# A change to a kernel

A Trainium2 kernel in raw Bass. Each change is traced through the code before it is run; then its result is given, and at the end why.

## The inputs

From the reference program:

~~~python
D_MODEL = 1024
BATCH = 1
SEQ = 256
DEPTH = 2
DEC_BATCH = 1
DEC_SEQ = 64
PAST_LEN = 512
CHUNK = 64
POOL_WINDOWS = (2, 4, 8, 16)
N_POOL_GROUPS = len(POOL_WINDOWS)
POOL_GW = D_MODEL // N_POOL_GROUPS
POOL_BUF = max(POOL_WINDOWS) - 1
WINDOW = 128
N_BACK = WINDOW // CHUNK
HEAD_DIM = 64
N_HEADS = D_MODEL // HEAD_DIM
N_KV_HEADS = 4
GROUP = N_HEADS // N_KV_HEADS
D_FF = 7 * D_MODEL // 2
N_EXPERTS = 8
TOP_K = 2
PLE_DIM = 256
EPS = 1e-6
N_A = DEPTH // 2
N_B = DEPTH - N_A
N_DENSE = (DEPTH + 1) // 2
N_MOE = DEPTH // 2
NEG = -1e30
kernel_name = 'yoco_pool_swa_sink_stream_step'
_drawn_inputs = setup_inputs
def setup_inputs(seed: int = 0) -> dict:
    key = jax.random.key(seed)
    ks = iter(jax.random.split(key, 40))
    f32 = jnp.float32
    def nrm(shape, scale=1.0):
        return jax.random.normal(next(ks), shape, f32) * scale
    kv_buf = _kv_buf_len()
    kvw = N_KV_HEADS * HEAD_DIM
    qw = N_HEADS * HEAD_DIM
    return {
        'x_prompt': nrm((BATCH, SEQ, D_MODEL)),
        'x_sample': nrm((DEC_BATCH, DEC_SEQ, D_MODEL)),
        'state_pool': nrm((N_A, DEC_BATCH, POOL_BUF, D_MODEL)),
        'cache_k': nrm((DEC_BATCH, kv_buf, N_KV_HEADS, HEAD_DIM)),
        'cache_v': nrm((DEC_BATCH, kv_buf, N_KV_HEADS, HEAD_DIM)),
        'p_prompt': nrm((DEPTH, BATCH, SEQ, PLE_DIM)),
        'p_sample': nrm((DEPTH, DEC_BATCH, DEC_SEQ, PLE_DIM)),
        'g_mix': 1.0 + nrm((DEPTH, D_MODEL), 0.05),
        'g_ffn': 1.0 + nrm((DEPTH, D_MODEL), 0.05),
        'g_ple': 1.0 + nrm((DEPTH, D_MODEL), 0.05),
        'g_kv': 1.0 + nrm((D_MODEL,), 0.05),
        'g_final': 1.0 + nrm((D_MODEL,), 0.05),
        'w_pool': nrm((N_A, N_POOL_GROUPS, POOL_GW, POOL_GW), POOL_GW ** -0.5),
        'pool_scale': 1.0 + nrm((N_A, D_MODEL), 0.1),
        'w_q': nrm((N_B, D_MODEL, qw), D_MODEL ** -0.5),
        'b_q': nrm((N_B, qw), 0.02),
        'w_k': nrm((D_MODEL, kvw), D_MODEL ** -0.5),
        'b_k': nrm((kvw,), 0.02),
        'w_v': nrm((D_MODEL, kvw), D_MODEL ** -0.5),
        'b_v': nrm((kvw,), 0.02),
        'w_o': nrm((N_B, qw, D_MODEL), qw ** -0.5),
        'sinks': nrm((N_B, N_HEADS), 0.5),
        'w1_dense': nrm((N_DENSE, D_MODEL, D_FF), D_MODEL ** -0.5),
        'w3_dense': nrm((N_DENSE, D_MODEL, D_FF), D_MODEL ** -0.5),
        'w2_dense': nrm((N_DENSE, D_FF, D_MODEL), D_FF ** -0.5),
        'w_router': nrm((N_MOE, D_MODEL, N_EXPERTS), D_MODEL ** -0.5),
        'b_router': nrm((N_MOE, N_EXPERTS), 0.01),
        'w1_moe': nrm((N_MOE, N_EXPERTS, D_MODEL, D_FF), D_MODEL ** -0.5),
        'w3_moe': nrm((N_MOE, N_EXPERTS, D_MODEL, D_FF), D_MODEL ** -0.5),
        'w2_moe': nrm((N_MOE, N_EXPERTS, D_FF, D_MODEL), D_FF ** -0.5),
        'w_ple_proj': nrm((DEPTH, PLE_DIM, D_MODEL), PLE_DIM ** -0.5),
        'w_ple_gate': nrm((DEPTH, D_MODEL, D_MODEL), D_MODEL ** -0.5),
    }
def setup_inputs(seed=0):
    import zlib
    import numpy as np
    out = dict(_drawn_inputs(seed))
    spreads = {}
    factors = {'g_ple': 2.957, 'b_q': 8.0, 'b_k': 3.053, 'sinks': 34.518, 'b_router': 4.858, 'b_v': 2.674}
    for name, (base, spread) in spreads.items():
        noise = np.random.default_rng([zlib.crc32(name.encode()), seed]).standard_normal(out[name].shape)
        drawn = base * np.exp(spread * noise) if base else spread * noise
        out[name] = __import__('jax').numpy.asarray(drawn.astype(out[name].dtype))
    for name, factor in factors.items():
        out[name] = (out[name] * factor).astype(out[name].dtype)
    return out
~~~

## The kernel

This version passes the check below. Parts that the changes do not touch are left out, as marked.

~~~python
import concourse.bass as bass
from concourse import mybir
from contextlib import ExitStack
F32 = mybir.dt.float32
F32R = mybir.dt.float32r
BF16 = mybir.dt.bfloat16
I32 = mybir.dt.int32
U32 = mybir.dt.uint32
ALU = mybir.AluOpType
ACT = mybir.ActivationFunctionType
AX = mybir.AxisListType
P = 128
D, TP, TS = 1024, 256, 64
T = TP + TS
KC = D // P
FF = 3584
FC = FF // P
NE = 8
HIST = 15
PADP, PADS = HIST, HIST + TP + HIST
LCAT = PADS + TS
# ... lines 22 to 24 left out
G_MIX0, G_FFN0, G_PLE0, G_KV, G_MIX1, G_FFN1, G_PLE1, G_FIN, POOL_SC, B_Q, B_K, B_V = range(12)
NVEC = 12
UNIT, NRAW, NSPL = 2048, 6, 3
Q_POOL = 0
Q_UP = 1
NUP = FF // 256
Q_DOWN = Q_UP + 2 * NUP
Q_PROJ = Q_DOWN + NUP
Q_GATE = Q_PROJ + 1
Q_K, Q_V = Q_GATE + 4, Q_GATE + 5
Q_Q = Q_V + 1
Q_O = Q_Q + 4
Q_MOE = Q_O + 4
# ... lines 38 to 40 left out
    SEQ += [("g", _b), ("u", _b), ("d", _b - 1)]
SEQ += [("d", NBK - 1)]
NU = 2 * len(SEQ)
POS = {s: 2 * n for n, s in enumerate(SEQ)}
QBANK = (0, 2, 6, 4)
PVBANK = (7, 4)
assert NU % NRAW == 0 and NU % NSPL == 0 and NRAW % NSPL == 0
RND = NU // NRAW
def build(nc, A):
    ctx = ExitStack()
    with ctx:
        def sb(name, shape, dt=F32):
            return ctx.enter_context(nc.sbuf_tensor("s_" + name, shape, dt))
        def sem(name):
            return ctx.enter_context(nc.semaphore(name))
        PS = ctx.enter_context(nc.psum_tensor("PS", [P, 8, 512], F32))
# ... lines 57 to 60 left out
        G = sb("G", [P, FC * T])
        xT = sb("xT", [P, KC, T])
        hT = sb("hT", [P, KC, T])
        sq = sb("sq", [P, KC * T])
        pT = sb("pT", [P, 2 * T])
# ... lines 66 to 71 stand in the diff
        tri = sb("tri", [P, P])
        identb = sb("identb", [P, P], BF16)
        mask = sb("mask", [P, 384], BF16)
        iota_i = sb("iota_i", [P, 16], I32)
        inv = sb("inv", [P, 16])
        iota = sb("iota", [P, T])
        wr = sb("wr", [P, KC, NE])
        rows = sb("rows", [1, NE])
        sinks = sb("sinks", [P, 40])
        st = sb("st", [P, 50])
        lg = sb("lg", [P, 3, NE])
# ... lines 83 to 98 left out
        Ah3, Al3 = view(Ah, 0, KC * T, KC), view(Al, 0, KC * T, KC)
        pAh, pAl = view(Ah, KC * T, 2 * T, 2), view(Al, KC * T, 2 * T, 2)
        L8 = KC * LCAT
        hcat, sA, sB = view(G, 0, L8, KC), view(G, L8, L8, KC), view(G, 2 * L8, L8, KC)
# ... lines 103 to 116 left out
        hrow = view(G, m0, 3 * D, 3)
        sgm, gum = view(G, 0, 1024, 2), view(G, 1024, 1024, 2)
        Pm = view(G, 2048, 384, 3)
        xgh, xgl = view(Ah, 0, KC * P, KC), view(Al, 0, KC * P, KC)
        gth, gtl = view(Ah, 1024, 1024, 8), view(Al, 1024, 1024, 8)
        ysh, ysl = view(Ah, 2048, 1024), view(Al, 2048, 1024)
        x_loaded, vec_loaded, small_loaded, hist_loaded, p_loaded, cache_loaded = (sem(n) for n in (
            "x_loaded", "vec_loaded", "small_loaded", "hist_loaded", "p_loaded", "cache_loaded"))
        raw_loaded = [sem(f"raw_loaded{s}") for s in range(NRAW)]
# ... lines 126 to 131 stand in the diff
        ph_ready, pl_ready = sem("ph_ready"), sem("pl_ready")
        silu_done, gu_ready, gh_ready, gl_ready = sem("silu_done"), sem("gu_ready"), sem("gh_ready"), sem("gl_ready")
        eple_ready, sig_ready = sem("eple_ready"), sem("sig_ready")
        k_ready, vT_ready, vt_done, v_ready, q_ready = (sem(n) for n in ("k_ready", "vT_ready", "vt_done", "v_ready", "q_ready"))
        score_done, max_ready, exp_done, p_ready = sem("score_done"), sem("max_ready"), sem("exp_done"), sem("p_ready")
        pT_done, pT_ready, pv_done, oh_ready, ol_ready = sem("pT_done"), sem("pT_ready"), sem("pv_done"), sem("oh_ready"), sem("ol_ready")
        lg_done, top_ready, gexp_ready, sel_ready, pos_done, routed = (sem(n) for n in (
            "lg_done", "top_ready", "gexp_ready", "sel_ready", "pos_done", "routed"))
        hrow_done, hrow_ready = sem("hrow_done"), sem("hrow_ready")
        msilu_done, gum_ready, t_done, th_ready, tl_ready = (sem(n) for n in ("msilu_done", "gum_ready", "t_done", "th_ready", "tl_ready"))
        P_ready, gath_done, xh_ready, xl_ready, slots_done, si_ready, PT_ready = (sem(n) for n in (
            "P_ready", "gath_done", "xh_ready", "xl_ready", "slots_done", "si_ready", "PT_ready"))
        scat_done, y_added, yh_ready, yl_ready, stepped = (sem(n) for n in ("scat_done", "y_added", "yh_ready", "yl_ready", "stepped"))
        block = ctx.enter_context(nc.Block())
        @block.sync
        def _(sp):
            def load(q, src, k, r=0):
                if q >= NRAW:
                    sp.wait_ge(lo_ready, r * NRAW + (q - NRAW + 1))
                if not isinstance(r, int):
                    sp.sem_inc(slots_freed, 1)
                sp.dma_start(raw[:, q % NRAW, :].rearrange("p (k n) -> p k n", k=k), src).then_inc(raw_loaded[q % NRAW], 16)
            def columns(w, u):
                return w[:, 256 * u:256 * u + 256].rearrange("(k p) n -> p k n", p=P)
            def expert(e, n, r=0):
                kind, b = SEQ[n // 2]
                one, h = bass.ds(e, 1), n % 2
                if kind == "d":
                    a = 512 * b + 256 * h
                    load(Q_MOE + n, A["w2_moe"][one, a:a + 256, :].rearrange("a (f p) n -> p (a f) n", p=P), 2, r)
                else:
                    w = A["w1_moe" if kind == "g" else "w3_moe"]
                    load(Q_MOE + n, w[one, 512 * h:512 * h + 512, 512 * b:512 * b + 512].rearrange("a (k p) n -> p (a k) n", p=P), 4, r)
            def embedding(layer, q, r=0):
# ... lines 166 to 173 stand in the diff
            w13 = [A[w].rearrange("(k p) n -> p k n", p=P) for w in ("w1_dense", "w3_dense")]
            with sp.Fori(0, 3) as i:
                for n in range(5, 11):
                    load(Q_UP + n, w13[n % 2][:, :, bass.ds(i * 768 + 256 * (n // 2), 256)], KC, i)
            for n in range(23, 2 * NUP):
# ... lines 179 to 188 left out
            sp.wait_ge(pl_ready, 1)
            sp.dma_start(pT[:, :].rearrange("p (k t) -> p k t", k=2), A["pT"][1].rearrange("(k p) t -> p k t", p=P)).then_inc(p_loaded, 16)
# ... lines 191 to 193 left out
            sp.wait_ge(k_ready, 2)
            sp.wait_ge(v_ready, 2)
            sp.wait_ge(cache_loaded, 32)
            sp.dma_start(A["kT_prompt"].rearrange("(a p) t -> p a t", p=P), kTt[:, :, TP - 128:TP]).then_inc(kv_stored, 16)
            sp.dma_start(A["kT_sample"].rearrange("(a p) t -> p a t", p=P), kTt[:, :, TP + 64:TP + 192]).then_inc(kv_stored, 16)
            sp.dma_start(A["v_prompt"], vv[:, 1, :]).then_inc(kv_stored, 16)
            sp.dma_start(A["v_sample"][0:64], vv[64:128, 3, :]).then_inc(kv_stored, 16)
            sp.dma_start(A["v_sample"][64:128], vv[0:64, 2, :]).then_inc(kv_stored, 16)
            for n in range(NRAW):
                expert(0, n)
            sp.wait_ge(routed, 1)
# ... lines 205 to 225 left out
        def _(pool):
# ... lines 227 to 229 left out
            pool.dma_start(hcat[:, :, PADS - HIST:PADS], A["histT"].rearrange("(k p) t -> p k t", p=P)).then_inc(hist_loaded, 16)
            pool.iota(iota_i[:, :], pattern=[[1, 16]], base=1, channel_multiplier=0).then_inc(consts, 1)
            pool.iota(iota[:, :], pattern=[[1, T]], base=0, channel_multiplier=0,
                      allow_small_or_imprecise_dtypes=True).then_inc(consts, 1)
            pool.iota(tg[:, :, 0], pattern=[[P, 3]], base=0, channel_multiplier=1,
                      allow_small_or_imprecise_dtypes=True).then_inc(consts, 1)
            pool.wait_ge(consts, 5)
            pool.affine_select(out=ident[:, :], in_=ones[:, :], compare_op=ALU.is_equal, fill=0.0, base=0,
                               pattern=[[-1, P]], channel_multiplier=1).then_inc(consts, 1)
            pool.affine_select(out=tri[:, :], in_=ones[:, :], compare_op=ALU.is_gt, fill=0.0, base=0,
                               pattern=[[1, P]], channel_multiplier=-1).then_inc(consts, 1)
            pool.memset(mask[:, :], 0.0).then_inc(consts, 1)
            pool.wait_ge(consts, 8)
            pool.tensor_copy(identb[:, :], ident[:, :]).then_inc(consts, 1)
            pool.wait_ge(consts, 9)
            pool.memset(mask[0:64, 192:256], NEG).then_inc(consts, 1)
            pool.wait_ge(consts, 10)
            pool.memset(mask[64:128, 0:64], NEG).then_inc(consts, 1)
            pool.wait_ge(consts, 11)
            pool.memset(mask[0:64, 320:384], NEG).then_inc(consts, 1)
            pool.wait_ge(hcat_ready, 16)
            for name, a in (("poolT_prompt", PADP + TP - HIST), ("poolT_sample", PADS + TS - HIST)):
                pool.dma_start(A[name].rearrange("(k p) t -> p k t", p=P), hcat[:, :, a:a + HIST]).then_inc(pool_stored, 16)
        NCONST = 12
        @block.scalar
        def _(act):
            act.dma_start(rows[0:1, :], A["rows"]).then_inc(small_loaded, 16)
            act.dma_start(sinks[:, :], A["sinks"]).then_inc(small_loaded, 16)
            act.dma_start(wr[:, :, :], A["w_router"].rearrange("(k p) n -> p k n", p=P)).then_inc(small_loaded, 16)
            act.dma_start(pT[:, :].rearrange("p (k t) -> p k t", k=2), A["pT"][0].rearrange("(k p) t -> p k t", p=P)).then_inc(p_loaded, 16)
            act.sem_inc(silu_done, 2)
            def hi(q, r=0):
                act.wait_ge(raw_loaded[q % NRAW], r * 16 + 16 * (q // NRAW + 1))
# ... lines 263 to 268 stand in the diff
                    nc.scalar.activation(sq3[:, c, :], xT[:, c, :], ACT.Square).then_inc(sq_ready, 1)
            def root(k):
                act.wait_ge(stat_done, k + 1)
                nc.scalar.activation(std[:, :], PS[:, 7, 0:T], ACT.Sqrt, bias=eps[:, :], scale=1.0 / D).then_inc(std_ready, 1)
            def high_h(s):
# ... lines 274 to 293 stand in the diff
                for f in range(2):
                    nc.scalar.activation(sg[:, f, :], PS[:, f, 0:T], ACT.Silu).then_inc(silu_done, 1)
            def high_gu(d, src):
                o = GUOFF[d % 3]
                nc.scalar.activation(view(Ah, o, 2 * T), src, ACT.Copy).then_inc(gh_ready, 1)
# ... lines 299 to 309 left out
            act.wait_ge(gu_ready, 2 * NUP + 2)
            act.wait_ge(unit_done, Q_DOWN)
            high_gu(1, G[:, 2 * T:4 * T])
            with act.Fori(0, 2) as i:
                for d in range(2, 8):
                    act.wait_ge(unit_done, i * 6 + (Q_DOWN + d - 2))
                    high_gu(d, G[:, bass.ds(i * (12 * T) + 2 * T * d, 2 * T)])
# ... lines 317 to 322 stand in the diff
            def gate_phase(layer, k, s, q, r, ahead):
                squares(k, 0, KC)
# ... lines 325 to 364 stand in the diff
                b0, o = 2 * (j % 2), 25 * (j % 2)
                neg, acc = st[:, o + 5:o + 10], st[:, o + 15:o + 20]
                act.wait_ge(max_ready, j + 1)
                if j >= 2:
                    act.wait_ge(pT_done, 2 * j - 2)
                for h in range(2):
                    nc.scalar.activation(pp[:, b0 + h, 0:256], PS[:, b0 + h, 0:256], ACT.Exp, scale=0.125,
                                         bias=neg[:, h:h + 1], accum_out=acc[:, h:h + 1])
                    nc.scalar.activation(pp[:, b0 + h, 256:384], PS[:, b0 + h, 256:384], ACT.Exp, scale=0.125,
                                         bias=neg[:, 2 + h:3 + h], accum_out=acc[:, 2 + h:3 + h])
                nc.scalar.activation(psm[:, j % 2, 0:192].rearrange("p (b n) -> p b n", b=2), PS[:, b0:b0 + 2, 384:480], ACT.Exp,
                                     scale=0.125, bias=neg[:, 4:5], accum_out=acc[:, 4:5])
                nc.scalar.activation(st[:, o + 20:o + 25], st[:, o + 10:o + 15], ACT.Exp).then_inc(exp_done, 1)
# ... lines 378 to 383 stand in the diff
            exps(0)
            exps(1)
            query(3)
            for j in range(KC):
# ... lines 388 to 392 left out
                    act.wait_ge(pT_done, 2 * j + n + 1)
                    nc.scalar.activation(pTr[:, 2 * (j % 2) + n, :], PS[:, 5 + n, :], ACT.Copy).then_inc(pT_ready, 1)
# ... lines 395 to 407 stand in the diff
                r = TS if t == 2 else P
                nc.scalar.activation(hrow[0:r, t, 512 * half:512 * half + 512], PS[0:r, 2 + n % 4, :], ACT.Copy).then_inc(hrow_ready, 1)
# ... lines 410 to 416 left out
            with act.Fori(0, m * NE + NE) as i:
# ... lines 418 to 420 left out
                for n in range(NU):
                    kind, b = SEQ[n // 2]
                    if n % 2 and kind == "g":
                        act.wait_ge(unit_done, i * NU + (Q_MOE + n + 1))
                        nc.scalar.activation(sgm[:, b % 2, :], PS[:, 2 + 2 * (b % 2), :], ACT.Silu).then_inc(msilu_done, 1)
# ... lines 426 to 431 left out
                    if n == NU - 1:
                        act.wait_ge(unit_done, i * NU + (Q_MOE + NU))
                        for hf in range(2):
                            nc.scalar.activation(ysh[:, 512 * hf:512 * hf + 512], PS[:, 6 + hf, :], ACT.Copy,
                                                 scale=si[:, 1:2]).then_inc(yh_ready, 1)
# ... lines 437 to 442 stand in the diff
        @block.tensor
        def _(pe):
            def mm(out, w, m, start, stop, **kw):
                return nc.tensor.matmul(out, w, m, start=start, stop=stop, **kw)
            def mm3(out, wh, wl, xh, xl, start, stop, **kw):
                mm(out, wh, xh, start, False, **kw)
                mm(out, wh, xl, False, False, **kw)
                return mm(out, wl, xh, False, stop, **kw)
            def unit(q, k, r=0):
                pe.wait_ge(lo_ready, r * NRAW + (q + 1))
                return (s[:, q % NSPL, :].rearrange("p (k n) -> p k n", k=k) for s in (Sh, Sl))
            def dense(out, wh, wl, c, xh, xl):
                for k in range(KC):
                    last = mm3(out, wh[:, k, P * c:P * c + P], wl[:, k, P * c:P * c + P], xh[:, k, :], xl[:, k, :], k == 0, k == KC - 1)
                return last
            pe.wait_ge(consts, NCONST)
# ... lines 459 to 464 left out
            wh, wl = unit(Q_POOL, KC)
            for c in range(KC):
                g, o = c // 2, P * (c % 2)
# ... lines 468 to 477 stand in the diff
                if j % 2 == 0:
                    pe.wait_ge(silu_done, r * 6 + (2 * b + 2))
                else:
                    pe.wait_ge(gu_ready, r * 6 + (2 * b + 2))
# ... lines 482 to 488 stand in the diff
                up_unit(j)
            def down_unit(d, r=0):
                wh, wl = unit(Q_DOWN + d, 2, r)
# ... lines 492 to 504 stand in the diff
                for d in range(2, 8):
                    down_unit(d, i)
            def gate_phase(layer, k, s, q, r):
                norm(k)
                wh, wl = unit(q, 2, r)
                pe.wait_ge(pl_ready, layer + 1)
                for c in range(KC):
                    if c == KC - 1:
# ... lines 513 to 537 stand in the diff
                    bank, o = b0 + b, 64 * b
                    mm(PS[:, bank, 0:384], identb[:, :], mask[:, :], True, False, skip_group_check=True)
                    mm(PS[:, bank, 0:256], qT[o:o + 64, j, P:2 * P], kTt[o:o + 64, a, 0:TP], False, False, skip_group_check=True)
                    mm(PS[:, bank, 256:384], qT[o:o + 64, j, 0:P], kTt[o:o + 64, a, 0:P], False, True, skip_group_check=True)
                for b in range(2):
                    o = 64 * b
                    for half in range(2):
                        last = mm(PS[o:o + 64, b0 + half, 384:480], qT[o:o + 64, j, TP:T],
# ... lines 546 to 552 stand in the diff
                    scores(0)
# ... lines 554 to 562 stand in the diff
                    for t in range(3):
                        n = TS if t == 2 else P
# ... lines 565 to 569 left out
            for j in range(KC):
                a = j // 4
                for n in range(2):
# ... lines 573 to 575 left out
                    for blk in range(4):
                        src = psm[:, j % 2, P * n:P * n + P] if blk == 3 else pp[:, 2 * (j % 2) + n, P * blk:P * blk + P]
# ... lines 578 to 585 left out
                for b in range(2):
                    o, h, bank = 64 * b, 2 * (j % 2) + b, PVBANK[j % 2]
# ... lines 588 to 592 left out
                    last = mm(PS[o:o + 64, bank, TP:T], vv[0:64, 2, vc:vc + 64], pTr[0:64, 2 * (j % 2) + 1, 384 + o:384 + o + 64], False, True)
                last.then_inc(pv_done, 1)
            pe.wait_ge(ol_ready, KC)
            for u in range(4):
                wh, wl = unit(Q_O + u, KC)
# ... lines 598 to 614 stand in the diff
                r = TS if t == 2 else P
                if n >= 4:
                    pe.wait_ge(hrow_ready, n - 3)
                for q in range(4):
                    last = nc.tensor.transpose(PS[0:r, 2 + n % 4, P * q:P * q + P], hT[:, 4 * half + q, P * t:P * t + r], ident[:, :])
# ... lines 620 to 642 left out
            def scatter(c):
                mm(PS[:, 1, 0:T], ysh[:, P * c:P * c + P], PT[:, :], True, False)
                mm(PS[:, 1, 0:T], ysl[:, P * c:P * c + P], PT[:, :], False, True).then_inc(scat_done, 1)
            pe.wait_ge(routed, 1)
            m = pe.value_load(extra[0:1, 0:1], min_val=0, max_val=2)
            with pe.Fori(0, m * NE + NE) as i:
# ... lines 649 to 655 left out
                def up(kind, b, h):
                    n = POS[kind, b] + h
                    bank = 2 + 2 * (b % 2) + (kind == "u")
# ... lines 659 to 664 left out
                    wh, wl = unit(Q_MOE + n, 4, i * RND)
# ... lines 666 to 677 left out
                def down(b, h):
                    if h == 0:
                        pe.wait_ge(tl_ready, i * NBK + (b + 2))
                    wh, wl = unit(Q_MOE + POS["d", b] + h, 2, i * RND)
# ... lines 682 to 701 left out
            pe.wait_ge(yl_ready, m * (2 * NE) + (2 * NE + 2))
            pe.wait_ge(PT_ready, m * NE + (NE + 1))
            for c in range(KC):
                pe.wait_ge(y_added, m * (NE * KC) + (NE * KC + c))
# ... lines 706 to 708 left out
        def _(v):
            links = [0]
            def link(ins):
                links[0] += 1
                ins.then_inc(chain, 1)
                v.wait_ge(chain, links[0])
            def lo(q, r=0):
                v.wait_ge(hi_ready, r * NRAW + (q + 1))
                nc.vector.tensor_tensor(Sl[:, q % NSPL, :], raw[:, q % NRAW, :], Sh[:, q % NSPL, :].bitcast(F32),
                                        ALU.subtract).then_inc(lo_ready, 1)
            def low(out, x, high, done):
                return nc.vector.tensor_tensor(out, x, high.bitcast(F32), ALU.subtract).then_inc(done, 1)
            def norm(k):
                v.wait_ge(std_ready, k + 1)
                link(nc.vector.reciprocal(rstd[:, :], std[:, :]))
# ... lines 724 to 731 stand in the diff
                        low_h(s, c - 1)
                if s is not None:
                    low_h(s, KC - 1)
            v.sem_inc(gu_ready, 2)
# ... lines 736 to 738 left out
            v.sem_inc(yl_ready, 2)
            v.wait_ge(consts, NCONST)
# ... lines 741 to 787 stand in the diff
                v.wait_ge(unit_done, r * 6 + (Q_UP + 2 * b + 2))
                for f in range(2):
                    nc.vector.tensor_tensor(out(f), sg[:, f, :], PS[:, 2 + f, 0:T], ALU.mult).then_inc(gu_ready, 1)
            with v.Fori(0, 4) as i:
# ... lines 792 to 806 left out
            with v.Fori(0, 2) as i:
                for d in range(2, 8):
                    v.wait_ge(gh_ready, i * 6 + (d + 1))
                    low_gu(d, G[:, bass.ds(i * (12 * T) + 2 * T * d, 2 * T)])
                    lo(Q_DOWN + d, i)
            lo(Q_PROJ)
            lo(Q_PROJ + 1)
# ... lines 814 to 821 stand in the diff
                scaled(g, s)
                lo(q + 3, r)
                for c in range(KC):
                    v.wait_ge(eple_ready, KC * layer + c + 1)
# ... lines 826 to 839 stand in the diff
            nc.vector.tensor_copy(vv[0:TS, 2, :], PS[0:TS, 5, 0:256]).then_inc(v_ready, 1)
            nc.vector.memset(psm[:, :, 192:256], 0.0).then_inc(v_ready, 1)
            for u in range(3):
                lo(Q_Q + u + 3)
            v.wait_ge(small_loaded, 48)
            def maxima(j):
# ... lines 846 to 853 left out
                nc.vector.tensor_tensor(ds_, sinks[:, 5 * j:5 * j + 5], mx, ALU.subtract).then_inc(max_ready, 1)
            def probabilities(j):
# ... lines 856 to 861 left out
                for h in range(2):
                    nc.vector.tensor_scalar(pp[:, b0 + h, 0:256], pp[:, b0 + h, 0:256], acc[:, h:h + 1], None, ALU.mult)
                    nc.vector.tensor_scalar(pp[:, b0 + h, 256:384], pp[:, b0 + h, 256:384], acc[:, 2 + h:3 + h], None, ALU.mult).then_inc(p_ready, 1)
# ... lines 865 to 871 left out
            lo(Q_Q + 6)
            for j in range(1, KC):
                if j < KC - 1:
                    maxima(j + 1)
# ... lines 876 to 889 stand in the diff
            v.wait_ge(chain, links[0])
            v.wait_ge(lg_done, 1)
            nc.vector.tensor_copy(lg[:, 0:2, :], PS[:, 0, 0:16].rearrange("p (t e) -> p t e", t=2))
            link(nc.vector.tensor_copy(lg[0:TS, 2, :], PS[0:TS, 0, 16:24]))
            for t in range(3):
                link(nc.vector.max(top[:, t, :], lg[:, t, :]))
                link(nc.vector.max_index(topi[:, t, :], top[:, t, :], lg[:, t, :]))
            nc.vector.tensor_tensor(rt[:, :, 0], top[:, :, 1], top[:, :, 0], ALU.subtract).then_inc(top_ready, 1)
            link(nc.vector.tensor_copy(rt[:, :, 2:4], topi[:, :, 0:2]))
            v.wait_ge(gexp_ready, 1)
            link(nc.vector.tensor_scalar(rt[:, :, 0], rt[:, :, 1], 1.0, None, ALU.add))
            link(nc.vector.reciprocal(rt[:, :, 0], rt[:, :, 0]))
# ... lines 902 to 914 left out
            nc.vector.tensor_scalar(posm[:, :, :], posm[:, :, :], -1.0, None, ALU.add).then_inc(stepped, 1)
# ... lines 916 to 920 left out
            def one_hots(e, steps):
# ... lines 922 to 926 left out
                nc.vector.tensor_scalar(posm[:, :, bass.ds(e, 1)], posm[:, :, bass.ds(e, 1)], float(-P), None, ALU.add).then_inc(stepped, 1)
# ... lines 928 to 984 left out
def kernel(**inputs):
# ... lines 986 to 1024 left out
    A, arrays = {}, {}
    for name, x in ins.items():
        arrays["in_" + name] = np.ascontiguousarray(x)
        A[name] = nc.dram_tensor("in_" + name, x.shape, mybir.dt.from_np(x.dtype), kind="ExternalInput").ap()
    for name, shape in outs.items():
        A[name] = nc.dram_tensor("out_" + name, shape, F32, kind="ExternalOutput").ap()
# ... lines 1031 to 1039 left out
~~~

## The check

Each version is built for the chip and then run in the instruction-level simulator with its race detector on. The run must end, and the outputs must be finite and agree with the reference within bounds. A version can fail by a data race, a semaphore race, a deadlock, NaN or inf, wrong values, a read of memory that it has not written, or a refusal by the build. The simulator fills memory that was never written with NaN and refuses most reads of bytes that still belong to an earlier tile.

## Change 1, to the kernel above

~~~diff
--- before.py
+++ after.py
@@ -66,6 +66,7 @@
         vec = sb("vec", [P, NVEC, KC])
         std = sb("std", [P, T])
         rstd = sb("rstd", [P, T])
+        spare = sb("spare", [P, 1])
         eps = sb("eps", [P, 1])
         ones = sb("ones", [P, P])
         ident = sb("ident", [P, P])
@@ -126,6 +127,7 @@
         pool_stored, kv_stored, y_stored = sem("pool_stored"), sem("kv_stored"), sem("y_stored")
         hi_ready, lo_ready, unit_done = sem("hi_ready"), sem("lo_ready"), sem("unit_done")
         slots_freed = sem("slots_freed")
+        half_done, part_done, kv_left = sem("half_done"), sem("part_done"), sem("kv_left")
         consts, hzero, chain = sem("consts"), sem("hzero"), sem("chain")
         sq_ready, stat_done, std_ready, x_ready = sem("sq_ready"), sem("stat_done"), sem("std_ready"), sem("x_ready")
         h_ready, hh_ready, hl_ready, hcat_ready = sem("h_ready"), sem("hh_ready"), sem("hl_ready"), sem("hcat_ready")
@@ -166,8 +168,10 @@
                 load(q, A["w_ple_proj"][layer].rearrange("(k p) n -> p k n", p=P), 2, r)
                 for u in range(4):
                     load(q + 1 + u, columns(A["w_ple_gate"][layer], u), KC, r)
+            xin = A["xT"].rearrange("(k p) t -> p k t", p=P)
+            for c in (0, 4):
+                sp.dma_start(xT[:, c:c + 4, :], xin[:, c:c + 4, :]).then_inc(x_loaded, 16)
             sp.dma_start(vec[:, :, :], A["vec"]).then_inc(vec_loaded, 16)
-            sp.dma_start(xT[:, :, :], A["xT"].rearrange("(k p) t -> p k t", p=P)).then_inc(x_loaded, 16)
             load(Q_POOL, A["w_pool"].rearrange("g (c p) n -> p (g c) n", p=P), KC)
             for n in range(2 * 3 - 1):
                 load(Q_UP + n, columns(A["w3_dense" if n % 2 else "w1_dense"], n // 2), KC)
@@ -263,6 +267,8 @@
                 if q >= NSPL:
                     act.wait_ge(unit_done, r * NRAW + (q - NSPL + 1))
                 nc.scalar.activation(Sh[:, q % NSPL, :], raw[:, q % NRAW, :], ACT.Copy).then_inc(hi_ready, 1)
+            def table(f):
+                nc.scalar.activation(spare[:, :], eps[:, :], f)
             def squares(k, c0, c1):
                 for c in range(c0, c1):
                     act.wait_ge(x_ready, KC * (k - 1) + c + 1)
@@ -274,20 +280,22 @@
                 for c in range(KC):
                     act.wait_ge(h_ready, KC * (s + (s == 5)) + c + 1)
                     nc.scalar.activation(Ah3[:, c, :], hT[:, c, :], ACT.Copy).then_inc(hh_ready, 1)
-            hi(0)
-            act.wait_ge(consts, NCONST)
-            act.wait_ge(x_loaded, 16)
+            act.wait_ge(consts, 2)
+            table(ACT.Sqrt)
             for c in range(KC):
+                if c % 4 == 0:
+                    act.wait_ge(x_loaded, 4 * c + 16)
                 nc.scalar.activation(sq3[:, c, :], xT[:, c, :], ACT.Square).then_inc(sq_ready, 1)
             root(0)
+            hi(0)
             hi(1)
             hi(2)
             act.wait_ge(vec_loaded, 16)
             high_h(0)
-            hi(3)
             squares(1, 0, KC)
             root(1)
             high_h(1)
+            hi(3)
             def silu(r, b):
                 act.wait_ge(unit_done, r * 6 + (Q_UP + 2 * b + 1))
                 act.wait_ge(gu_ready, r * 6 + (2 * b + 2))
@@ -317,6 +325,7 @@
                     hi(Q_DOWN + d, i)
             hi(Q_PROJ)
             hi(Q_PROJ + 1)
+            table(ACT.Sqrt)
             act.wait_ge(p_loaded, 16)
             nc.scalar.activation(view(Ah, KC * T, 2 * T), pT[:, :], ACT.Copy).then_inc(ph_ready, 1)
             hi(Q_PROJ + 2)
@@ -325,40 +334,49 @@
                 root(k)
                 high_h(s)
                 for c in range(KC):
-                    if c == 0:
+                    if c < KC - 1:
+                        act.wait_ge(part_done, 7 * (15 + layer) + c + 1)
+                    else:
                         act.wait_ge(unit_done, r * NRAW + (q + 1))
-                        hi(q + 3, r)
                     nc.scalar.activation(ep3[:, c, :], PS[:, c, 0:T], ACT.Copy).then_inc(eple_ready, 1)
+                hi(q + 3, r)
                 for u in range(4):
-                    act.wait_ge(unit_done, r * NRAW + (q + 2 + u))
                     for c in (2 * u, 2 * u + 1):
+                        if c % 2:
+                            act.wait_ge(unit_done, r * NRAW + (q + 2 + u))
+                        else:
+                            act.wait_ge(half_done, 12 * layer + u + 1)
                         if c >= 2:
                             act.wait_ge(x_ready, KC * k + c - 1)
                         nc.scalar.activation(sig[:, c % 2, :], PS[:, c, 0:T], ACT.Sigmoid).then_inc(sig_ready, 1)
-                    if ahead or u == 0:
-                        hi(q + 4 + u, r)
+                    if u == 3:
+                        table(ACT.Sqrt)
                     if u:
                         squares(k + 1, 2 * u - 2, 2 * u)
+                    if u < 3 and (ahead or u == 0):
+                        hi(q + 4 + u, r)
                 squares(k + 1, KC - 2, KC)
                 root(k + 1)
             gate_phase(0, 2, 2, Q_PROJ, 0, True)
             high_h(3)
+            hi(Q_GATE + 6)
+            high_h(4)
             act.dma_start(kTt[:, :, TP:TP + 128], A["cache_kT"].rearrange("(a p) t -> p a t", p=P)).then_inc(cache_loaded, 16)
             act.dma_start(vv[:, 3, :], A["cache_v"]).then_inc(cache_loaded, 16)
-            act.wait_ge(unit_done, Q_K + 1)
+            hi(Q_K + 3)
             for a in range(2):
                 nc.scalar.activation(kTt[:, a, 0:TP], PS[:, 4 + a, 0:TP], ACT.Identity, bias=vec[:, B_K, a:a + 1])
                 nc.scalar.activation(kTt[:, a, TP + 128:NKEY], PS[:, 4 + a, TP:T], ACT.Identity,
                                      bias=vec[:, B_K, a:a + 1]).then_inc(k_ready, 1)
-            hi(Q_K + 3)
-            act.wait_ge(unit_done, Q_V + 1)
-            high_h(4)
             for a in range(2):
                 nc.scalar.activation(vT[:, a, :], PS[:, 6 + a, 0:T], ACT.Identity, bias=vec[:, B_V, a:a + 1]).then_inc(vT_ready, 1)
             hi(Q_V + 3)
             def query(u):
-                act.wait_ge(unit_done, Q_Q + u + 1)
                 for c in (2 * u, 2 * u + 1):
+                    if c % 2:
+                        act.wait_ge(unit_done, Q_Q + u + 1)
+                    else:
+                        act.wait_ge(half_done, 5 + u)
                     nc.scalar.activation(qT[:, c, :], PS[:, QBANK[u] + c % 2, 0:T], ACT.Identity, bias=vec[:, B_Q, c:c + 1]).then_inc(q_ready, 1)
                 hi(Q_Q + u + 3)
             def exps(j):
@@ -378,6 +396,7 @@
             def high_o(j):
                 act.wait_ge(pv_done, j + 1)
                 nc.scalar.activation(Ah3[:, j, :], PS[:, PVBANK[j % 2], 0:T], ACT.Copy).then_inc(oh_ready, 1)
+            table(ACT.Exp)
             query(0)
             query(1)
             query(2)
@@ -395,13 +414,17 @@
                 if j:
                     high_o(j - 1)
             high_o(KC - 1)
+            table(ACT.Sqrt)
+            hi(Q_O + 3)
             for u in range(4):
-                hi(Q_O + u + 3)
                 squares(4, 2 * u, 2 * u + 2)
+                if u < 3:
+                    hi(Q_O + u + 4)
             root(4)
+            table(ACT.Exp)
             act.wait_ge(top_ready, 1)
             nc.scalar.activation(rt[:, :, 1], rt[:, :, 0], ACT.Exp).then_inc(gexp_ready, 1)
-            act.wait_ge(kv_stored, 80)
+            table(ACT.Silu)
             for n in range(6):
                 act.wait_ge(hrow_done, n + 1)
                 t, half = n // 2, n % 2
@@ -437,6 +460,7 @@
                     hi(Q_MOE + n + NSPL, i * RND)
             end = m * (NE * RND) + (NE - 1) * RND
             act.wait_ge(p_loaded, 32)
+            table(ACT.Sqrt)
             act.wait_ge(y_added, m * (NE * KC) + (NE * KC + KC))
             nc.scalar.activation(view(Ah, KC * T, 2 * T), pT[:, :], ACT.Copy).then_inc(ph_ready, 1)
             gate_phase(1, 5, 5, Q_MOE + NU, end, False)
@@ -468,10 +492,9 @@
                 pe.wait_ge(hl_ready, 2 * g + 2)
                 for i in (2 * g, 2 * g + 1):
                     last = mm3(PS[:, 7 - c, 0:T], wh[:, i, o:o + P], wl[:, i, o:o + P], Ah3[:, i, :], Al3[:, i, :], i == 2 * g, i == 2 * g + 1)
-                if c == KC - 1:
-                    last.then_inc(unit_done, 1)
+                last.then_inc(unit_done if c == KC - 1 else part_done, 1)
+            pe.wait_ge(x_ready, 1)
             norm(1)
-            pe.wait_ge(hl_ready, 2 * KC)
             def up_unit(j, r=0):
                 wh, wl = unit(Q_UP + j, KC, r)
                 b = j // 2
@@ -482,7 +505,21 @@
                 for f in range(2):
                     last = dense(PS[:, 2 * (j % 2) + f, 0:T], wh, wl, f, Ah3, Al3)
                 last.then_inc(unit_done, 1)
-            with pe.Fori(0, 4) as i:
+            def chunk_by_chunk(q, banks, s, left=None):
+                w = [tuple(unit(q + n, KC)) for n in range(len(banks))]
+                for k in range(KC):
+                    pe.wait_ge(hl_ready, KC * s + k + 1)
+                    for (wh, wl), bank in zip(w, banks):
+                        for f in range(2):
+                            last = mm3(PS[:, bank + f, 0:T], wh[:, k, P * f:P * f + P], wl[:, k, P * f:P * f + P], Ah3[:, k, :], Al3[:, k, :],
+                                       k == 0, k == KC - 1, skip_group_check=True)
+                    if left is not None and k < KC - 1:
+                        last.then_inc(left, 1)
+                last.then_inc(unit_done, len(banks))
+            chunk_by_chunk(Q_UP, (0, 2), 1)
+            for j in range(2, 6):
+                up_unit(j)
+            with pe.Fori(1, 4) as i:
                 for j in range(6):
                     up_unit(j, i)
             for j in range(24, 2 * NUP):
@@ -492,13 +529,13 @@
                 pe.wait_ge(gl_ready, r * 6 + (d + 1))
                 o = GUOFF[d % 3]
                 gh, gl = view(Ah, o, 2 * T, 2), view(Al, o, 2 * T, 2)
-                for f in range(2):
-                    for c in range(KC):
-                        if d == 0 and f == 0 and c == 4:
-                            pe.wait_ge(gu_ready, 2 * NUP + 2)
+                for c in range(KC):
+                    if d == 0 and c == 4:
+                        pe.wait_ge(gu_ready, 2 * NUP + 2)
+                    for f in range(2):
                         last = mm3(PS[:, 7 - c, 0:T], wh[:, f, P * c:P * c + P], wl[:, f, P * c:P * c + P], gh[:, f, :], gl[:, f, :],
                                    d == 0 and f == 0, True, skip_group_check=True)
-                last.then_inc(unit_done, 1)
+                    last.then_inc(unit_done if c == KC - 1 else part_done, 1)
             down_unit(0)
             down_unit(1)
             with pe.Fori(0, 2) as i:
@@ -513,25 +550,18 @@
                         pe.wait_ge(std_ready, k + 1)
                     for i in range(2):
                         last = mm3(PS[:, c, 0:T], wh[:, i, P * c:P * c + P], wl[:, i, P * c:P * c + P], pAh[:, i, :], pAl[:, i, :], i == 0, i == 1)
-                last.then_inc(unit_done, 1)
+                    last.then_inc(unit_done if c == KC - 1 else part_done, 1)
                 pe.wait_ge(hl_ready, KC * (s + 1))
                 for u in range(4):
                     wh, wl = unit(q + 1 + u, KC, r)
                     for f in range(2):
                         pe.wait_ge(eple_ready, KC * layer + 2 * u + f + 1)
-                        last = dense(PS[:, 2 * u + f, 0:T], wh, wl, f, Ah3, Al3)
-                    last.then_inc(unit_done, 1)
+                        dense(PS[:, 2 * u + f, 0:T], wh, wl, f, Ah3, Al3).then_inc(unit_done if f else half_done, 1)
                 pe.wait_ge(sig_ready, KC * (layer + 1))
                 norm(k + 1)
             gate_phase(0, 2, 2, Q_PROJ, 0)
-            pe.wait_ge(hl_ready, 4 * KC)
             pe.wait_ge(std_ready, 4)
-            for q in (Q_K, Q_V):
-                wh, wl = unit(q, KC)
-                for a in range(2):
-                    last = dense(PS[:, 4 + 2 * (q - Q_K) + a, 0:T], wh, wl, a, Ah3, Al3)
-                last.then_inc(unit_done, 1)
-            pe.wait_ge(hl_ready, 5 * KC)
+            chunk_by_chunk(Q_K, (4, 6), 3, kv_left)
             def scores(j):
                 a, b0 = j // 4, 2 * (j % 2)
                 for b in range(2):
@@ -546,7 +576,6 @@
                                   kTt[o:o + 64, a, TP + 96 * half:TP + 96 * half + 96], True, True, skip_group_check=True)
                 last.then_inc(score_done, 1)
             for u in range(4):
-                wh, wl = unit(Q_Q + u, KC)
                 if u == 3:
                     pe.wait_ge(cache_loaded, 32)
                     pe.wait_ge(q_ready, 2)
@@ -554,9 +583,15 @@
                     pe.wait_ge(q_ready, 4)
                     scores(1)
                     pe.wait_ge(v_ready, 3)
+                if u == 2:
+                    pe.wait_ge(vT_ready, 2)
+                wh, wl = unit(Q_Q + u, KC)
                 for f in range(2):
-                    last = dense(PS[:, QBANK[u] + f, 0:T], wh, wl, f, Ah3, Al3)
-                last.then_inc(unit_done, 1)
+                    for k in range(KC):
+                        pe.wait_ge(hl_ready, 4 * KC + k + 1)
+                        last = mm3(PS[:, QBANK[u] + f, 0:T], wh[:, k, P * f:P * f + P], wl[:, k, P * f:P * f + P], Ah3[:, k, :], Al3[:, k, :],
+                                   k == 0, k == KC - 1)
+                    last.then_inc(unit_done if f else half_done, 1)
                 if u == 0:
                     pe.wait_ge(vT_ready, 2)
                     pe.wait_ge(k_ready, 2)
@@ -598,17 +633,17 @@
                 if u >= 2:
                     pe.wait_ge(x_ready, 3 * KC + 2 * u - 2)
                 for f in range(2):
-                    last = dense(PS[:, 2 * (u % 2) + f, 0:T], wh, wl, f, Ah3, Al3)
-                last.then_inc(unit_done, 1)
+                    dense(PS[:, 2 * (u % 2) + f, 0:T], wh, wl, f, Ah3, Al3).then_inc(unit_done if f else half_done, 1)
             norm(4)
             pe.wait_ge(small_loaded, 48)
-            pe.wait_ge(h_ready, 6 * KC)
+            for k in range(KC):
+                pe.wait_ge(h_ready, 5 * KC + k + 1)
+                for t in range(3):
+                    n = TS if t == 2 else P
+                    mm(PS[0:n, 0, 8 * t:8 * t + 8], hT[:, k, P * t:P * t + n], wr[:, k, :], k == 0, False, skip_group_check=True)
             for t in range(3):
                 n = TS if t == 2 else P
-                out = PS[0:n, 0, 8 * t:8 * t + 8]
-                for k in range(KC):
-                    mm(out, hT[:, k, P * t:P * t + n], wr[:, k, :], k == 0, False)
-                last = mm(out, ones[0:1, 0:n], rows[0:1, :], False, True)
+                last = mm(PS[0:n, 0, 8 * t:8 * t + 8], ones[0:1, 0:n], rows[0:1, :], False, True, skip_group_check=True)
             last.then_inc(lg_done, 1)
             for n in range(6):
                 t, half = n // 2, n % 2
@@ -724,8 +759,12 @@
             def low_h(s, c):
                 v.wait_ge(hh_ready, KC * s + c + 1)
                 low(Al3[:, c, :], hT[:, c, :], Ah3[:, c, :], hl_ready)
-            def scaled(g, s=None):
+            def scaled(g, s=None, left=False):
                 for c in range(KC):
+                    if left and c < KC - 1:
+                        v.wait_ge(kv_left, c + 1)
+                    elif left:
+                        v.wait_ge(unit_done, Q_V + 1)
                     nc.vector.scalar_tensor_tensor(out=hT[:, c, :], in0=xT[:, c, :], scalar=vec[:, g, c:c + 1], in1=rstd[:, :],
                                                    op0=ALU.mult, op1=ALU.mult).then_inc(h_ready, 1)
                     if s is not None and c:
@@ -741,47 +780,46 @@
             link(nc.vector.tensor_copy(st[:, 0:16], iota_i[:, :]))
             link(nc.vector.reciprocal(inv[:, :], st[:, 0:16]))
             v.wait_ge(vec_loaded, 16)
-            lo(0)
             norm(0)
-            for c in range(KC):
-                for a, b, o in ((0, TP, PADP), (TP, T, PADS)):
-                    nc.vector.scalar_tensor_tensor(out=hcat[:, c, o:o + b - a], in0=xT[:, c, a:b], scalar=vec[:, G_MIX0, c:c + 1],
-                                                   in1=rstd[:, a:b], op0=ALU.mult, op1=ALU.mult).then_inc(hcat_ready, 1)
-            v.wait_ge(hcat_ready, 16)
             v.wait_ge(hzero, 1)
             v.wait_ge(hist_loaded, 16)
-            link(nc.vector.tensor_tensor(sA[:, :, 1:], hcat[:, :, 1:], hcat[:, :, 0:LCAT - 1], ALU.add))
-            def diff(g, w, s):
+            for g, w in enumerate((2, 4, 8, 16)):
                 k = slice(2 * g, 2 * g + 2)
-                link(nc.vector.tensor_tensor(s[:, k, PADP:PADP + w - 1], s[:, k, PADP:PADP + w - 1],
+                for c in (2 * g, 2 * g + 1):
+                    for a, b, o in ((0, TP, PADP), (TP, T, PADS)):
+                        nc.vector.scalar_tensor_tensor(out=hcat[:, c, o:o + b - a], in0=xT[:, c, a:b], scalar=vec[:, G_MIX0, c:c + 1],
+                                                       in1=rstd[:, a:b], op0=ALU.mult, op1=ALU.mult).then_inc(hcat_ready, 1)
+                v.wait_ge(hcat_ready, 4 * g + 4)
+                src, n = hcat, 1
+                for dst in (sA, sB, sA, sB)[0:g + 1]:
+                    link(nc.vector.tensor_tensor(dst[:, k, 2 * n - 1:], src[:, k, 2 * n - 1:], src[:, k, n - 1:LCAT - n], ALU.add))
+                    src, n = dst, 2 * n
+                link(nc.vector.tensor_tensor(src[:, k, PADP:PADP + w - 1], src[:, k, PADP:PADP + w - 1],
                                              inv[:, None, 0:w - 1].broadcast_to([P, 2, w - 1]), ALU.mult))
-                nc.vector.tensor_tensor(hT[:, k, 0:w - 1], s[:, k, PADP:PADP + w - 1], hcat[:, k, PADP:PADP + w - 1], ALU.subtract)
+                nc.vector.tensor_tensor(hT[:, k, 0:w - 1], src[:, k, PADP:PADP + w - 1], hcat[:, k, PADP:PADP + w - 1], ALU.subtract)
                 for o, a, n in ((PADP + w - 1, w - 1, TP - w + 1), (PADS, TP, TS)):
-                    last = nc.vector.scalar_tensor_tensor(out=hT[:, k, a:a + n], in0=s[:, k, o:o + n], scalar=1.0 / w, in1=hcat[:, k, o:o + n],
+                    last = nc.vector.scalar_tensor_tensor(out=hT[:, k, a:a + n], in0=src[:, k, o:o + n], scalar=1.0 / w, in1=hcat[:, k, o:o + n],
                                                           op0=ALU.mult, op1=ALU.subtract)
                 last.then_inc(h_ready, 2)
-            link(nc.vector.tensor_tensor(sB[:, 2:, 3:], sA[:, 2:, 3:], sA[:, 2:, 1:LCAT - 2], ALU.add))
-            diff(0, 2, sA)
-            link(nc.vector.tensor_tensor(sA[:, 4:, 7:], sB[:, 4:, 7:], sB[:, 4:, 3:LCAT - 4], ALU.add))
-            diff(1, 4, sB)
-            low_h(0, 0)
-            low_h(0, 1)
-            link(nc.vector.tensor_tensor(sB[:, 6:, 15:], sA[:, 6:, 15:], sA[:, 6:, 7:LCAT - 8], ALU.add))
-            diff(2, 8, sA)
-            low_h(0, 2)
-            low_h(0, 3)
-            diff(3, 16, sB)
-            for c in range(4, KC):
-                low_h(0, c)
+                if g == 0:
+                    lo(0)
+                else:
+                    low_h(0, 2 * g - 2)
+                    low_h(0, 2 * g - 1)
+            low_h(0, 6)
+            low_h(0, 7)
             lo(1)
-            lo(2)
-            v.wait_ge(unit_done, Q_POOL + 1)
             for c in range(KC):
+                if c < KC - 1:
+                    v.wait_ge(part_done, c + 1)
+                else:
+                    v.wait_ge(unit_done, Q_POOL + 1)
                 nc.vector.scalar_tensor_tensor(out=xT[:, c, :], in0=PS[:, 7 - c, 0:T], scalar=vec[:, POOL_SC, c:c + 1],
                                                in1=xT[:, c, :], op0=ALU.mult, op1=ALU.add).then_inc(x_ready, 1)
-            lo(3)
+            lo(2)
             norm(1)
             scaled(G_FFN0, 1)
+            lo(3)
             v.wait_ge(pool_stored, 32)
             def glu_dense(r, b, out):
                 v.wait_ge(silu_done, r * 6 + (2 * b + 4))
@@ -814,8 +852,11 @@
             v.wait_ge(ph_ready, 1)
             low(view(Al, KC * T, 2 * T), pT[:, :], view(Ah, KC * T, 2 * T), pl_ready)
             lo(Q_PROJ + 2)
-            v.wait_ge(unit_done, Q_PROJ)
             for c in range(KC):
+                if c < KC - 1:
+                    v.wait_ge(part_done, 7 * NUP + c + 1)
+                else:
+                    v.wait_ge(unit_done, Q_PROJ)
                 nc.vector.tensor_tensor(xT[:, c, :], xT[:, c, :], PS[:, 7 - c, 0:T], ALU.add).then_inc(x_ready, 1)
             def gate_phase(layer, k, s, g, q, r, ahead):
                 norm(k)
@@ -826,14 +867,14 @@
                     v.wait_ge(sig_ready, KC * layer + c + 1)
                     link(nc.vector.tensor_tensor(gtm[:, c % 2, :], sig[:, c % 2, :], ep3[:, c, :], ALU.mult))
                     nc.vector.tensor_tensor(xT[:, c, :], xT[:, c, :], gtm[:, c % 2, :], ALU.add).then_inc(x_ready, 1)
-                    if c % 2 and (ahead or c == 1):
+                    if c % 2 and c < KC - 1 and (ahead or c == 1):
                         lo(q + 4 + c // 2, r)
             gate_phase(0, 2, 2, G_PLE0, Q_PROJ, 0, True)
             norm(3)
             scaled(G_KV, 3)
+            lo(Q_GATE + 6)
+            scaled(G_MIX1, 4, True)
             lo(Q_K + 3)
-            v.wait_ge(unit_done, Q_V + 1)
-            scaled(G_MIX1, 4)
             lo(Q_V + 3)
             v.wait_ge(vt_done, 1)
             nc.vector.tensor_copy(vv[:, 0:2, :], PS[:, 4, :].rearrange("p (t n) -> p t n", t=2)).then_inc(v_ready, 1)
@@ -876,14 +917,18 @@
                     probabilities(j + 1)
                 low_o(j - 1)
             low_o(KC - 1)
+            lo(Q_O + 3)
             for u in range(4):
-                v.wait_ge(unit_done, Q_O + u + 1)
                 for c in (2 * u, 2 * u + 1):
+                    if c % 2:
+                        v.wait_ge(unit_done, Q_O + u + 1)
+                    else:
+                        v.wait_ge(half_done, 9 + u)
                     nc.vector.tensor_tensor(xT[:, c, :], xT[:, c, :], PS[:, c % 4, 0:T], ALU.add).then_inc(x_ready, 1)
-                lo(Q_O + u + 3)
+                if u < 3:
+                    lo(Q_O + u + 4)
             norm(4)
             scaled(G_FFN1)
-            v.wait_ge(kv_stored, 80)
             for z in (lg[:, :, :], gate[:, :, :], sel[:, :, :], ysh.bitcast(F32), ysl.bitcast(F32), PT[:, :].bitcast(F32)):
                 nc.vector.memset(z, 0.0).then_inc(chain, 1)
                 links[0] += 1
~~~

### Trace

1. The diff, in order.
 - `spare [P,1]` is added, 4 bytes per partition, with semaphores `half_done`, `part_done`, `kv_left`.
 - The xT load becomes two DMAs on `x_loaded` (total 32), issued before vec.
 - ACT gets `table(f)` (reads `eps`, writes `spare`); `hi(0)` and `hi(3)` move.
 - Gate phase, query, K/V and O use finer counts.
 - ACT and DVE lose `wait_ge(kv_stored, 80)`.
 - PE: pool, down, proj and gate increments; `chunk_by_chunk` for the first two up units and for K/V; `Fori(1,4)`; per-chunk router matmuls.
 - DVE: pool stage per group, `scaled(..., left)`, moved `lo` calls.

2. `part_done` counts. Pool gives 7 (c=0..6). Each `down_unit` gives 7, and there are NUP=14, so 98; the total is 105 = 7*15. Projection in layer 0 gives 106..112. ACT waits `7*(15+layer)+c+1`: 106 for c=0, 112 for c=6. DVE's final down wait is `7*NUP+c+1` = 99 for c=0: pool 7 plus 13 units*7 = 98, so 99 is chunk 0 of the last unit. For layer 1: 112+c+1 = 113, following layer 0's 112. All increments come from PE in order, so the counts agree.

3. `half_done`. Gate layer 0 gives 1..4, query 5..8, O 9..12, gate layer 1 13..16. The waits are `12*layer+u+1`, `5+u`, `9+u`. They match.

4. `unit_done`. Pool 1; `chunk_by_chunk(Q_UP,(0,2),1)` adds 2 at its end, giving 3; j=2..5 bring 7; `Fori(1,4)` continues. K/V adds 2 at the end of both units. Does any wait for the first of a pair close a cycle? `chunk_by_chunk` needs `lo_ready` 2 and 3, so hi(1), hi(2), lo(1), lo(2). hi(2) needs no `unit_done`; hi(3) waits `unit_done` 1 (pool). ACT issues hi(3) after high_h(1), and DVE does lo(3) after scaled(G_FFN0). PE finishes pool before. Order holds: DVE lo(2) follows x_ready, ACT has hi(2) before high_h(0).

5. K/V: Q_K=Q_GATE+4, Q_V=Q_GATE+5. Both units must be staged before either finishes. Q_GATE+4 = Q_PROJ+5 and Q_GATE+5 = Q_PROJ+6. hi order in ACT's gate phase: `hi(q+3)`, then u=0,1,2 give q+4,q+5,q+6; previously u=3 gave q+7 = Q_GATE+6. Now `hi(Q_GATE+6)` follows high_h(3). It waits `unit_done` Q_GATE+6-3+1 = Q_GATE+4, the four gates complete; no K needed. `hi(Q_K+3)` waits Q_K+1, satisfied when the pair completes, after high_h(4).
 Does high_h(4) need K/V done? DVE's `scaled(G_MIX1,4,True)` waits kv_left c+1, up to 7, then `unit_done` Q_V+1. kv_left increments for k=0..6 follow hl_ready 24+k+1, produced by scaled(G_KV,3), which finishes fully before. high_h(4) waits h_ready 8*4+c+1. DVE's low_h(4,c-1) waits hh_ready. The pair: PE chunk k read Ah3/Al3 chunk k, then kv_left; DVE overwrites hT c, ACT overwrites Ah3 c after h_ready. The last chunk is guarded by unit_done. No cycle.

6. `lo(Q_GATE+6)` sits on DVE after scaled(G_KV,3); ACT's matching hi comes after high_h(3). In-order production holds. Raw slot reuse: lo increments free raw.
 Gate phase lo(q+6) comes at c=5, from ACT u=2. ACT at u=2 does sigmoids 4,5, squares, then hi(q+6). DVE at c=5 waits sig_ready 6, then raises x_ready, then lo(q+6). ACT squares(k+1,2,4) need x_ready for c=2,3; they precede. hi(q+6) waits unit_done q+4, the second gate. No cycle. For layer 1, ahead False: u==0 only gives q+4; DVE c==1 likewise.

7. PSUM under the partial waits. Projection banks 0..7: ACT reads bank c after chunk c, while PE writes bank c+1. Each chunk has its own bank, fine. `dense` for gate chunk 0 waits eple_ready. Sigmoid of bank 2u reads after half_done while PE writes 2u+1. Down: the loop is now c outer, f inner; on d=0 c=0 f=0 starts with `start=True` for bank 7-c, one start per bank. Then f=1 accumulates. The gu_ready wait at c==4 still precedes banks 3..0, which hold the last up outputs. DVE's x add reads bank 7-c after part_done from the last d, and nothing later writes until gate_phase's norm(k) (bank 7) and projection. Projection c=0 targets bank 0, whose reader is DVE at c=7: the left-out norm lines plus `std_ready` at c==7. In gate_phase `norm(k)` comes first and waits sq_ready, which ACT issues after all eight x_ready, so the reads have ended.

8. Pool output: banks 7-c; DVE reads 7..0. c=0 is bank 7, and norm's statistics use bank 7. PE's added `pe.wait_ge(x_ready, 1)` covers that bank 7 read. `chunk_by_chunk` then writes banks 0,1,2,3, read by DVE for c=7..4; hl_ready 9 follows all x_ready. The norm 1 row in bank 7 is read by ACT root before high_h(1). Pool c=0 writes bank 7 itself, after root(0), since hl_ready(0) derives from rstd. Closed.

9. Query with interleaved waits: QBANK 0,2,6,4. u=0 writes bank 0,1 and u=1 banks 2,3: gate sigmoids done, since sig_ready 8 was waited. At u=2 banks 6,7 need ACT's vT reads: the added `vT_ready` 2. Bank 7 had norm statistics, then K/V, both closed. u=0 then waits vT_ready and does the transposes. K/V banks are (4,6): K in 4,5 and V in 6,7; bank 7 held norm 3 statistics, covered by `std_ready, 4`. Banks 4..6 were sigmoid sources. Query 3 banks 4,5 wait `v_ready` 3.
 ACT order: hi(Q_K+3) = Q_Q+1 before k_ready; hi(Q_V+3) = Q_Q+2. Unit Q_Q+0 = Q_GATE+6. DVE performs lo(Q_K+3), lo(Q_V+3). Unit Q_Q(1) after u=0: hi needs Q_K+1. Fine. hl_ready for query is 32+k+1, matching s=4.

10. Query half reading: ACT reads bank 0 while PE writes bank 1. QT scores wait q_ready 2 and 4. For u=3, the `unit` call moved after scores(0); harmless. hi(Q_Q+u+3) remains at the query tail. hi(Q_O+3) = Q_Q+7: query(3) gave Q_Q+6 = Q_O+2; Q_O+3 then follows, waiting unit_done Q_O+1, i.e. O unit 0. The last loop gives Q_O+4..6, again in order; DVE likewise lo(Q_O+3), then after u. Is O unit 0 dependent on ACT beyond high_o(7)? ol_ready 8 only. ACT's hi(Q_O+3) waits O unit 0, then squares. O unit 3 needs lo(Q_O+3), which DVE does before its adds; PE u=2 waits x_ready 3*8+2: adds for c=0,1 follow lo(Q_O+3), which needs unit 0 only. No cycle.

11. The removed `kv_stored` waits guarded reuse of memory. The stores read kTt and vv. hrow is `view(G, m0, ...)`; the placement of kTt, vv, hrow, gate and PT is in left-out lines. ysh is `view(Ah, 2048, 1024)`, apart from kTt unless kTt is aliased there. ACT writes hrow after the dropped wait. 12. Step 11 stays undecided: the printed lines do not show whether a later write shares bytes with the stored tiles. It is possible only.

13. `table(ACT.Sqrt)` after `consts` 2 reads `eps`. Pool's later wait for 5 and its own additions to 12 fit two writes before three iotas; the writer of `eps` is in left-out lines. `spare` is never read, and only ACT writes it.

14. Pool stage by group: spans for n=1,2,4,8 are dst from 1,3,7,15 and src from n-1, so the lengths equal LCAT-2n+1. Group 3 ends in sB, w=16, PADP=15. `hcat_ready` waits 4,8,12,16 match four writes per group. Values agree with the old sums.

15. Router: each `t` region has k==0 starting. In bank 0, t=1's start at k=0 clears bits in t=0's quadrants. Then k=1 for t=0 would overwrite rather than add? Order for k=0 is t=0,1,2 with start each. By the Trainium skill's PSUM page, `first_mm` clears the whole bank × quadrants. If `start` means that flag, after k=0 t=0's columns 0..7 have clear bits, and k=1 overwrites t=0's k=0 term. 16. The same clearing, run with numbers. k=0: t=0 writes columns 0..7 on 128 partitions; t=1 starts at 8..15 and clears bank 0 on all four quadrants; t=2 starts at 16..23 and clears quadrants 0 and 1. k=1: t=0 finds clear bits and overwrites, losing `hT` chunk 0; t=1 loses chunk 0 on partitions 0..63; t=2 keeps all. `skip_group_check=True` silences the group check only. The old order ran all k of one t before the next start. About an eighth of each logit is lost for most prompt tokens, so expert choice and gates change. The mean lost term is of the order of a third of the logit spread, well beyond rounding.

17. Back to `x_loaded`: two DMAs in flight share it, and ACT waits 16 for c=0. The skill's DMA page warns that a later DMA's engine increments can fill such a count. So chunks 0..3 may be read early. Whether the checker counts two DMAs of one queue as unordered is not settled here.

18. Ranking. The router loss happens on every schedule and is finite. The shared `x_loaded` count is a possible semaphore race, and the dropped `kv_stored` waits a possible data race. The forecast is finite but wrong values from the router logits, with the semaphore race as the main alternative.

Verdict before the run: it gives wrong values (chance of passing: 6 in 100).

### Result

The version failed with a semaphore race.

~~~text
SemaphoreRace: Activation (I-876) waits for semaphore $100 x_loaded >= 16, which can be met by SP (I-52) (incremented it to 16) and also by SP (I-53) (incremented it to 32): on hardware the wait may pass after either.
~~~

## Trying a fix

Step 17 found this: SP's I-52 and I-53 load the two xT halves and share `x_loaded`, so ACT's first wait for 16 can be filled from both. Each half needs its own semaphore. The router loss of step 16, which this race hid, is mended too: one start in bank 0.

~~~diff
--- before.py
+++ after.py
@@ -129,4 +129,5 @@
         slots_freed = sem("slots_freed")
         half_done, part_done, kv_left = sem("half_done"), sem("part_done"), sem("kv_left")
+        x_rest = sem("x_rest")
         consts, hzero, chain = sem("consts"), sem("hzero"), sem("chain")
         sq_ready, stat_done, std_ready, x_ready = sem("sq_ready"), sem("stat_done"), sem("std_ready"), sem("x_ready")
@@ -170,6 +171,6 @@
                     load(q + 1 + u, columns(A["w_ple_gate"][layer], u), KC, r)
             xin = A["xT"].rearrange("(k p) t -> p k t", p=P)
-            for c in (0, 4):
-                sp.dma_start(xT[:, c:c + 4, :], xin[:, c:c + 4, :]).then_inc(x_loaded, 16)
+            for c, done in ((0, x_loaded), (4, x_rest)):
+                sp.dma_start(xT[:, c:c + 4, :], xin[:, c:c + 4, :]).then_inc(done, 16)
             sp.dma_start(vec[:, :, :], A["vec"]).then_inc(vec_loaded, 16)
             load(Q_POOL, A["w_pool"].rearrange("g (c p) n -> p (g c) n", p=P), KC)
@@ -285,5 +286,5 @@
             for c in range(KC):
                 if c % 4 == 0:
-                    act.wait_ge(x_loaded, 4 * c + 16)
+                    act.wait_ge(x_rest if c else x_loaded, 16)
                 nc.scalar.activation(sq3[:, c, :], xT[:, c, :], ACT.Square).then_inc(sq_ready, 1)
             root(0)
@@ -641,5 +642,5 @@
                 for t in range(3):
                     n = TS if t == 2 else P
-                    mm(PS[0:n, 0, 8 * t:8 * t + 8], hT[:, k, P * t:P * t + n], wr[:, k, :], k == 0, False, skip_group_check=True)
+                    mm(PS[0:n, 0, 8 * t:8 * t + 8], hT[:, k, P * t:P * t + n], wr[:, k, :], k == 0 and t == 0, False, skip_group_check=True)
             for t in range(3):
                 n = TS if t == 2 else P
~~~

Each half now fills only its own count to 16, so neither of ACT's waits can be met by the other DMA. In the router the start at k=0, t=0 clears bank 0 on all four quadrants; t=1 and t=2 then overwrite their clear columns, and later chunks add. One semaphore is added. The main risk left is a data race from the dropped `kv_stored` waits, since the placement of hrow against kTt and vv is not printed. Chance of passing: 58 in 100.

The patched version failed with a data race.

~~~text
RaceCondition: Single-core race (core 0)
WRITE(s_spare) without proper synchronization with prior op WRITE(s_spare) which is Activation instruction #303, but this WRITE is only synchronized with Activation instructions through #302.
Prior Instruction I-1460 : ACT Activation out=[dt.float32@s_spare_set:[[1, 128], [1, 1]]] in=[dt.float32@s_eps_set:[[1, 128], [1, 1]], 0, 1, 0] func=ActivationFunctionType.Exp 
Current Instruction I-1463 : ACT Activation out=[dt.float32@s_spare_set:[[1, 128], [1, 1]]] in=[dt.float32@s_eps_set:[[1, 128], [1, 1]], 0, 1, 0] func=ActivationFunctionType.Silu 
~~~

### A second try, on top of the first

The `x_loaded` fault is gone; a fault that it hid shows. Both instructions in the message are ACT's: I-1460 is `table(ACT.Exp)` after `root(4)`, number 303, and I-1463 is the added `table(ACT.Silu)`. Both write `spare`. The only wait between them is `top_ready` 1, and DVE's chain to it reaches back to `std_ready`, raised by `root(4)`, number 302. Nothing there waits on 303. This repair makes the second write wait for the first. `gexp_ready` is raised by the activation right after 303, so waiting for it on ACT suffices and takes no space. The next pair is closed already: hrow_done 5 needs `hrow_ready` 1, raised after the Silu write. The last pair has the `y_added` chain and gate phase between.

~~~diff
--- before.py
+++ after.py
@@ -426,4 +426,5 @@
             act.wait_ge(top_ready, 1)
             nc.scalar.activation(rt[:, :, 1], rt[:, :, 0], ACT.Exp).then_inc(gexp_ready, 1)
+            act.wait_ge(gexp_ready, 1)
             table(ACT.Silu)
             for n in range(6):
~~~

ACT completes its instructions in order, so `gexp_ready` 1 covers number 303 before Silu writes `spare`. The wait cannot deadlock: the increment belongs to the instruction just before it, and DVE's wait for at least 1 is unaffected. Two doubts remain: the hrow writes lost their `kv_stored` wait and likely depend on left-out placements, and the router values have not yet been compared. DVE's memsets, which lost the same wait, come before `top_ready` and drew no message. Chance of passing: 64 in 100.

The patched version passed the check.

The run confirms that the patched version passes; it was not run on a chip. The wait on `gexp_ready` gives a real order between the two `spare` writes and cures the race that the checker reported. `spare` is never read, so no output depends on that order: this wait meets the checker's rule and changes no result. It gives up ACT running ahead into `table(ACT.Silu)` before the gate exponential completes; the two-part load stays. The change to one start in bank 0 was never tested alone, so the try's router loss "which this race hid" is not proven.

## Why change 1 failed

By the Trainium skill's page on DMA, completion is not FIFO per issuing engine, and a wait on a semaphore that two DMAs in flight share can pass on the second one's increments. The kernel before the change had one `xT` DMA on `x_loaded` and one wait for 16, so the count meant one thing.

By that page a chip would be exposed too: the Squares of chunks 0 to 3 could read stale bytes. Not run.

The runs showed a second fault: for the checker, program order on ACT does not order two writes of the same bytes. The later write needs a wait whose count covers the earlier one, or an explicit drain between them, even where the bytes are never read. `spare` came with the change, and for the Exp and Silu writes no printed wait gave that order; the next pair was closed by the waits on `hrow_done` and `hrow_ready` that were already there.

The trace in hindsight. Step 17 found the right lines but closed with "Whether the checker counts two DMAs of one queue as unordered is not settled here", and step 18 ranked it as only "a possible semaphore race". The page it cited settles the order, and no wait stands between the two `dma_start` calls. The wait also guards ACT's first reads of `xT`, long before the router.

Step 13 noted that "`spare` is never read, and only ACT writes it" and went no further. Both halves are true, but they do not exclude a race between two writes, and the second run reported one.

Steps 15 and 16 name a further fault, the interleaved starts in bank 0. By the PSUM page it stands on its own, if `start` means `first_mm`; no run shows it, since the patched version starts only at k=0, t=0.

The `kv_stored` suspicion of steps 11 and 12 is not borne out: the patched version does not restore those waits, and it passed the check.

Step 6 has a miscount: `hi(q+6)` waits for `unit_done` q+4, which is the third gate unit (q+3), not the second. ACT has already waited for that count at c=5, so the step's conclusion of no cycle is not affected.

To carry over. When one DMA is split into several on the same semaphore, check each wait for less than the full total: with the transfers in flight together, a partial count does not say which one landed. Check a scratch tile that is only written as well: this checker asks for an order among its writes.
